# A change to a kernel

A Trainium2 kernel in Tile for eight cores. Each change is traced through the code before it is run; then its result is given, and at the end why.

## The inputs

From the reference program:

~~~python
D_MODEL = 1024
BATCH = 1
SEQ = 1024
DEPTH = 2
DEC_BATCH = 1
DEC_SEQ = 512
PAST_LEN = 128
HEAD_DIM = 64
CONV_WIDTH = D_MODEL // 2
CONV_K = 3
SWA_HEADS = D_MODEL // 128
SWA_KV_HEADS = SWA_HEADS // 4
WINDOW = 128
AX_HEADS = D_MODEL // 128
AX_KV_HEADS = AX_HEADS // 4
DIFF_HEADS = D_MODEL // 256
MEM_HEADS = 4
N_MEM = 256
GRID_W = 64
Q_BLOCK = 128
ROPE_THETA = 10000.0
EPS = 1e-6
NEG = -1e30
SWA_Q = SWA_HEADS * HEAD_DIM
SWA_KV = SWA_KV_HEADS * HEAD_DIM
AX_Q = AX_HEADS * HEAD_DIM
AX_KV = AX_KV_HEADS * HEAD_DIM
DIFF_QK = 2 * DIFF_HEADS * HEAD_DIM
DIFF_V = DIFF_HEADS * 2 * HEAD_DIM
MEM_WIDTH = MEM_HEADS * HEAD_DIM
MIX_WIDTH = CONV_WIDTH + SWA_Q + MEM_WIDTH
EVEN_SPLITS = (CONV_WIDTH, CONV_WIDTH, CONV_WIDTH, SWA_Q, SWA_KV, SWA_KV, MEM_WIDTH, MIX_WIDTH)
ODD_SPLITS = (AX_Q, AX_KV, AX_KV, DIFF_QK, DIFF_QK, DIFF_V, MEM_WIDTH, MIX_WIDTH)
IN_WIDTH = sum(EVEN_SPLITS)
N_EVEN = (DEPTH + 1) // 2
N_ODD = DEPTH // 2
_drawn_inputs = setup_float32
def setup_float32(seed: int = 0) -> dict:
    key = jax.random.key(0)
    ks = jax.random.split(key, 18)
    f32 = jnp.float32
    nrm = lambda k, shp, sc: jax.random.normal(k, shp, f32) * sc
    gain = lambda k, shp: 1.0 + 0.02 * jax.random.normal(k, shp, f32)
    return {
        'x_prompt': nrm(ks[0], (BATCH, SEQ, D_MODEL), 1.0),
        'x_sample': nrm(ks[1], (DEC_BATCH, DEC_SEQ, D_MODEL), 1.0),
        'mem_prompt': nrm(ks[2], (BATCH, N_MEM, D_MODEL), 1.0),
        'mem_sample': nrm(ks[3], (DEC_BATCH, N_MEM, D_MODEL), 1.0),
        'norm_g': gain(ks[4], (DEPTH, D_MODEL)),
        'w_in': nrm(ks[5], (DEPTH, D_MODEL, IN_WIDTH), D_MODEL ** -0.5),
        'w_out': nrm(ks[6], (DEPTH, MIX_WIDTH, D_MODEL), MIX_WIDTH ** -0.5),
        'mem_norm_g': gain(ks[7], (DEPTH, D_MODEL)),
        'w_mem_kv': nrm(ks[8], (DEPTH, D_MODEL, 2 * MEM_WIDTH), D_MODEL ** -0.5),
        'mem_qk_g': gain(ks[9], (DEPTH, 2, HEAD_DIM)),
        'conv_w': nrm(ks[10], (N_EVEN, CONV_K, CONV_WIDTH), CONV_K ** -0.5),
        'swa_qk_g': gain(ks[11], (N_EVEN, 2, HEAD_DIM)),
        'swa_sink': nrm(ks[12], (N_EVEN, SWA_HEADS), 0.5),
        'ax_qk_g': gain(ks[13], (N_ODD, 2, HEAD_DIM)),
        'diff_qk_g': gain(ks[14], (N_ODD, 2, HEAD_DIM)),
        'diff_lambda': nrm(ks[15], (N_ODD, 4, HEAD_DIM), 0.1),
        'diff_subln_g': gain(ks[16], (N_ODD, 2 * HEAD_DIM)),
    }
def setup_float32(seed=0):
    import zlib
    import numpy as np
    out = dict(_drawn_inputs(seed))
    spreads = {}
    factors = {'norm_g': 3.167,
     'mem_norm_g': 8.0,
     'mem_qk_g': 8.0,
     'swa_qk_g': 8.0,
     'swa_sink': 8.0,
     'ax_qk_g': 8.0,
     'diff_qk_g': 8.0,
     'diff_subln_g': 8.0}
    for name, (base, spread) in spreads.items():
        noise = np.random.default_rng([zlib.crc32(name.encode()), seed]).standard_normal(out[name].shape)
        drawn = base * np.exp(spread * noise) if base else spread * noise
        out[name] = __import__('jax').numpy.asarray(drawn.astype(out[name].dtype))
    for name, factor in factors.items():
        out[name] = (out[name] * factor).astype(out[name].dtype)
    return out
def setup_inputs():
    return {k: jnp.asarray(v).astype(jnp.bfloat16) for k, v in setup_float32(0).items()}
~~~

## The kernel

This version passes the check below. Parts that the changes do not touch are left out, as marked.

~~~python
import math
import ml_dtypes
import numpy as np
import concourse.bass as bass
from concourse import mybir, replica_groups as rg
from concourse.libnrt import PhysicalAddress
BF = mybir.dt.bfloat16
HF = mybir.dt.float16
F32 = mybir.dt.float32
AF = mybir.ActivationFunctionType
ALU = mybir.AluOpType
AX = mybir.AxisListType
GROUPS = [list(range(8))]
EPS = 1e-6
# ... lines 15 to 46 left out
        ps = np.arange(64) + 64 * c
# ... lines 48 to 75 left out
def kernel(tc, ins, outs):
    nc = tc.nc
    PE, V, S, G, SY = nc.tensor, nc.vector, nc.scalar, nc.gpsimd, nc.sync
# ... lines 79 to 85 left out
    with ExitStack() as es:
        cst = es.enter_context(tc.tile_pool(name="cst", bufs=1))
        wp = es.enter_context(tc.tile_pool(name="wp", bufs=6))
        wk = es.enter_context(tc.tile_pool(name="wk", bufs=2))
# ... lines 90 to 94 left out
        psS = pses.enter_context(tc.tile_pool(name="psS", bufs=2, space=bass.MemoryType.PSUM))
        psO = pses.enter_context(tc.tile_pool(name="psO", bufs=1, space=bass.MemoryType.PSUM))
        def pA(shape=(128, 512), dt=F32):
            return psA.tile(list(shape), dt, name="pA", tag="pA")
        def pG(shape=(128, 512), dt=F32):
            return psG.tile(list(shape), dt, name="pG", tag="pG")
# ... lines 101 to 118 left out
        S.dma_start(out=GrA[16:32, :], in_=ins["norm_g"][:, :].rearrange("l (k p) -> (l k) p", p=128))
        S.dma_start(out=GrA[32:48, :], in_=ins["mem_norm_g"][:, :].rearrange("l (k p) -> (l k) p", p=128))
# ... lines 121 to 128 left out
        perm1, perm2 = ca[:, 260:388], ca[:, 388:516]
# ... lines 130 to 136 left out
        def loadw(name, l, c0, c1, after=None):
# ... lines 138 to 184 left out
        def pow_neg_half(dst, src, n, rows=slice(0, 128)):
            if n < 3:
                G.tensor_tensor(dst, src, nhalf[rows, 0:n], ALU.pow)
                return
            y = wk.tile([128, 32], F32, name="nw", tag="nw", bufs=4)
            t = wk.tile([128, 32], F32, name="nt", tag="nt", bufs=4)
            yv, tv = y[rows, 0:n], t[rows, 0:n]
            V.tensor_scalar(yv.bitcast(mybir.dt.int32), src.bitcast(mybir.dt.int32), -0.5, 1595932665.0, ALU.mult, ALU.add)
            for it, (c0, c1) in enumerate(((-0.703952253, 0.703952253 * 2.38924456), (-0.5, 1.5))):
                V.tensor_tensor(tv, yv, yv, ALU.mult)
                V.scalar_tensor_tensor(tv, tv, c0, src, ALU.mult, ALU.mult)
                V.scalar_tensor_tensor(dst if it == 1 else yv, tv, c1, yv, ALU.add, ALU.mult)
# ... lines 197 to 218 left out
        ms.enter_context(tc.manual_schedule(engines={mybir.EngineType.DVE, mybir.EngineType.Pool}))
        to = norm_rows(XO, 128, "xo")
# ... lines 221 to 232 left out
        def mm8(ps, lhsT, rhs, n=8):
            for k in range(n):
                PE.matmul(ps, lhsT=lhsT(k), rhs=rhs(k), start=(k == 0), stop=(k == n - 1))
        def rstd_hilo(st, n, rows, a, b, nm_):
            v = wk.tile([128, 32], F32, name="hv", tag="hv", bufs=4)
# ... lines 238 to 245 left out
        def bcast_mm(ps, hi, lo, c0, cn, rows):
            m = 128 // cn
            for g in range(cn):
                for j, t_ in enumerate((hi, lo)):
                    PE.matmul(ps[m * g:m * g + m], lhsT=t_[0:rows, c0 + g:c0 + g + 1].to_broadcast([rows, m]),
                              rhs=ident[0:rows, 0:rows], start=(j == 0), stop=(j == 1))
        rq0 = rope_tab(sl["c196"], sl["s196"], 196, 0, "rq0", early)
        def mm8p(ps, w, j, rhs):
            for k in range(8):
                for g in range(2):
                    PE.matmul(ps[64 * g:64 * g + 64], lhsT=w[:, k, 256 * g + 64 * j:256 * g + 64 * j + 64], rhs=rhs(k),
                              start=(k == 0), stop=(k == 7))
# ... lines 258 to 266 left out
        P0, S0 = slice(1, 129), slice(131, 195)
# ... lines 268 to 274 left out
        def q_gemm(pr):
# ... lines 276 to 278 left out
            qb = early.tile([128, 2, 196], HF, name="qb", tag="qb", bufs=2)
            S.copy(qb[:], ps[:, :, :])
            sq = wk.tile([128, 2, 196], BF, name="sq", tag="sq")
# ... lines 282 to 303 left out
        q0 = q_gemm(0)
# ... lines 305 to 315 left out
        def mq_block(ps, w, base, rhs, n):
            for i in range(2):
                mm8(ps[:, i, :], lambda k: w[:, k, base + 128 * i:base + 128 * i + 128], rhs)
        mqT = [cst.tile([128, 2, 128], HF if l == 0 else BF, name=f"mqT{l}") for l in range(2)]
        mqbd = [cst.tile([128, 2, 128], HF if l == 0 else BF, name=f"mqbd{l}") for l in range(2)]
        def mq_evac(l, ps, st, pc, sc):
            n = ps.shape[2]
            G.memset(mqbd[l][:], 0.0)
            sq = wk.tile([128, 2, 196], BF, name="sq", tag="sq")
            S.activation(sq[:, :, 0:n], ps, AF.Square)
            S.copy(mqT[l][:], ps[:, :, pc])
            for g in range(2):
                h = slice(64 * g, 64 * g + 64)
                V.tensor_copy(mqbd[l][h, :, 64 * g:64 * g + 64], ps[h, :, sc])
            for i in range(2):
                head_stats(st, sq[:, i, 0:n], 16 + 2 * i, pc, sc)
        ps = pG((128, 2, 196))
# ... lines 333 to 335 left out
            v = wk.tile([128, 32], F32, name="hv", tag="hv", bufs=4)
# ... lines 337 to 341 left out
        scl0 = cst.tile([128, 32], F32, name="scl0")
# ... lines 343 to 369 left out
        _, khi, klo = rstd_hilo(kst[:, 0:12], 12, 128, 1.0 / 64, EPS, "k0")
# ... lines 371 to 404 left out
        def evac(dst, src):
            evn[0] += 1
            if evn[0] % 2:
                S.copy(dst, src)
            else:
                V.tensor_copy(dst, src)
        def small(n=4, nm_="sm"):
            return wk.tile([128, n], F32, name=nm_, tag=nm_, bufs=4)
# ... lines 413 to 479 left out
        def mem_v():
            mvp = pG((128, 256))
            for l in range(2):
                mm8(mvp[64 * l:64 * l + 64, :], lambda k: mT[l][:, k, :], lambda k: wm[l][:, k, 256:512])
            S.copy(msend[:, 256:512], mvp[:, :])
            mst = pA((64, 8))
# ... lines 486 to 488 left out
        def mem_send():
            mhi, mlo = mem_rs
            mbc = pA((128, 4, 64))
            for i in range(4):
                bcast_mm(mbc[:, i, :], mhi, mlo, 2 * i, 2, 64)
# ... lines 494 to 499 left out
            for l in range(2):
# ... lines 501 to 504 left out
                if l == 0:
                    wo[0] = cst.tile([128, 10, 1024], BF, name="wo", tag="wo")
                    G.tensor_copy(wo[0][:, :, 0:1], mall[:, 0, 0:10].unsqueeze(2))
# ... lines 508 to 510 left out
        def swa_prompt(u):
            P = wk.tile([128, 4, 384], HF, name="P", tag="P")
            sm, bias = small(4, "sum"), small(4, "bias")
            for jj in range(2):
                j = 2 * u + jj
                sp = [psS.tile([128, 512], F32, name="S", tag="S") for _ in range(2)]
                for g in range(2):
                    PE.matmul(sp[g][:, 0:384], lhsT=qT0[G_[g], j, :], rhs=kT0[G_[g], 0:384], start=True, stop=True)
                softmax_masked([sp[g][:, 0:384] for g in range(2)], P, 384, scl0[:, 2 * j:2 * j + 2], 2 * jj, sl["mp"], nskj[:, j, :], bias, sm)
                yield
            sink_sums(sm, bias, skj[:, 2 * u:2 * u + 2, :])
            D = diags(sm, 4)
            yield
            yield from swa_pv(P, D, [(i, 128 * i, 128) for i in range(3)],
                              lambda O, g: gated(0, slice(4 + 2 * u, 6 + 2 * u), G_[g], O[G_[g], :].rearrange("p (a b c) -> p a b c", a=2, b=2)[:, :, g, :],
                                                 P0, slice(0, 128)))
        def swa_sample():
            P = wk.tile([128, 4, 384], HF, name="P", tag="P")
            sm, bias = small(4, "sum"), small(4, "bias")
            for jj in range(2):
                sp = [psS.tile([128, 512], F32, name="S", tag="S") for _ in range(2)]
                for i in range(2):
                    PE.matmul(sp[i][:, 0:320], lhsT=qbd0[:, 2 * jj + i, :], rhs=kT0[:, 384:704], start=True, stop=True)
                softmax_masked([t[:, 0:320] for t in sp], P, 320, scl0[:, 20 + 2 * jj:22 + 2 * jj], 2 * jj, sl["ms"],
                               nsks[:, 2 * jj:2 * jj + 2], bias, sm)
                yield
            sink_sums(sm, bias, sks[:])
            D = diags(sm, 4)
            yield
            yield from swa_pv(P, D, [(3, 0, 128), (4, 128, 64), (5, 192, 128)],
                              lambda O, g: gated(0, slice(4, 8), G_[g], O[G_[g], :].rearrange("p (a b c) -> p a b c", a=4, b=2)[:, :, g, :],
                                                 S0, slice(128, 192)))
        def swa_pv(P, D, tiles, fin):
            O, PTs = None, []
            for i in range(4):
                if i < 3:
                    vt, a0, n = tiles[i]
                    T = pA((128, 4, 128))
                    for s_ in range(4):
                        PE.matmul(T[0:n, s_, :], lhsT=P[:, s_, a0:a0 + n], rhs=D[:, s_, :], start=True, stop=True)
                    PT = wk.tile([128, 4, 128], HF, name="PT", tag="PT", bufs=3)
                    evac(PT[0:n], T[0:n])
                    PTs.append(PT)
                if i:
                    if O is None:
                        O = psO.tile([128, 512], F32, name="O", tag="O")
                    vt, a0, n = tiles[i - 1]
                    PE.matmul(O[:, :], lhsT=v0[0:n, vt, :], rhs=PTs[i - 1][0:n].rearrange("p a b -> p (a b)"), start=(i == 1), stop=(i == 3))
                if i == 3:
# ... lines 560 to 570 stand in the diff
                for g in range(2):
                    s_ = 2 * t_ + g
                    softmax(sp[g][:, 0:256], P[:, s_, 0:256], 256, scl[:, 16 + s_:17 + s_], s_, nmax, bias, sm)
                yield
            D = diags(sm, 4)
# ... lines 576 to 614 stand in the diff
                              start=(kt == 0), stop=(kt == 1))
            for g in range(2):
                gated(l, slice(8, 10), G_[g], O[G_[g], :, g, :], zq, slice(128, 192))
        wz0c = loadw("w_in", 0, 3584, 3840)
        wgc = loadw("w_in", 0, 512, 1024)
        whc = loadw("w_in", 0, 1024, 1536)
        wgb = loadw("w_in", 0, 0, 512)
        def z0_tiles(tiles, w, paired, c0):
            ps = pG((128, 2, 196))
            for i in range(2):
                c = tiles[i] - c0
                if paired:
                    mm8p(ps[:, i, :], w, c, hr)
                else:
                    mm8(ps[:, i, :], lambda k: w[:, k, 128 * c:128 * c + 128], hr)
                if i == 1:
                    z_tile(0, ps, 196, list(tiles))
                yield
        def conv(u):
            def gemm(w):
                ps = pG((128, 2, 196))
                for i in range(2):
                    t_ = 2 * u + i
                    mm8(ps[:, i, :], lambda k: w[:, k, 128 * t_:128 * t_ + 128], hr)
                    if i == 0:
                        yield
                return ps
            gcp = yield from gemm(wgc)
            gcs = early.tile([128, 2, 196], F32, name="gcs", tag="gcs", bufs=1)
            S.copy(gcs[:], gcp[:])
            yield
            hcp = yield from gemm(whc)
# ... lines 647 to 649 left out
            for i in range(2):
                t_ = 2 * u + i
                S.activation(cv[:, i, 1:195], inner[:, i, 1:195], AF.Copy, scale=gc[52 + t_])
                V.scalar_tensor_tensor(cv[:, i, 1:195], inner[:, i, 0:194], gc[48 + t_], cv[:, i, 1:195], ALU.mult, ALU.add)
                V.scalar_tensor_tensor(cv[:, i, 1:195], inner[:, i, 2:196], gc[56 + t_], cv[:, i, 1:195], ALU.mult, ALU.add)
            yield
            gbp = yield from gemm(wgb)
# ... lines 657 to 659 left out
            V.tensor_tensor(yT[0][:, t2, 0:128], gz[:, :, P0], cv[:, :, P0], ALU.mult)
            V.tensor_tensor(yT[0][:, t2, 128:192], gz[:, :, S0], cv[:, :, S0], ALU.mult)
            yield
        wo = [None, None]
        def load_wo(l):
            w = ins["w_out"]
            if wo[l] is None:
                wo[l] = cst.tile([128, 10, 1024], BF, name="wo", tag="wo")
# ... lines 668 to 675 left out
        def wo0_first(u):
            wo0[u] = ps = pG((128, 2, 192))
# ... lines 678 to 681 left out
        x1T = cst.tile([128, 8, 192], BF, name="x1T")
        hp = cst.tile([128, 8, 192], BF, name="hp")
        sq1 = early.tile([128, 8, 192], BF, name="sq1")
        def fillers():
            mem_k()
            yield
            mem_v()
            yield
            yield from z0_tiles((4, 5), wz0b, True, 4)
            mem_send()
            yield
            yield from z0_tiles((6, 7), wz0b, True, 4)
            yield from z0_tiles((8, 9), wz0c, False, 8)
            yield from z0_tiles((0, 1), wz0a, False, 0)
            yield from z0_tiles((2, 3), wz0a, False, 0)
            yield from conv(0)
            yield from conv(1)
            for u in range(3):
                wo0_first(u)
                yield
# ... lines 702 to 708 stand in the diff
                for _ in range(2 if si < 3 else 1):
                    next(fl, None)
            for st in (d, e, fl):
                for _ in st:
                    pass
        wdk1 = loadw("w_in", 1, 1280, 1792)
        wkv1 = loadw("w_in", 1, 512, 768)
        wdv1 = loadw("w_in", 1, 1792, 2304)
        wmq1 = loadw("w_in", 1, 2304, 2560)
        wz1c = loadw("w_in", 1, 3584, 3840)
        wdq1 = loadw("w_in", 1, 768, 1280)
        for u in range(4):
# ... lines 721 to 730 left out
            S.activation(x1T[:, 2 * u:2 * u + 2, :], ps[:], AF.Copy, scale=0.5)
            for i in range(2):
                f = 2 * u + i
                V.tensor_scalar(hp[:, f, :], x1T[:, f, :], gc[24 + f], None, ALU.mult)
            S.activation(sq1[:, 2 * u:2 * u + 2, :], x1T[:, 2 * u:2 * u + 2, :], AF.Square)
        xst = psO.tile([128, 2], F32, name="xst", tag="O")
# ... lines 737 to 742 left out
        late = es.enter_context(tc.tile_pool(name="late", bufs=1, reuse_waits="tile"))
        yT[1] = late.tile([128, 10, 192], BF, name="yT1")
        zs[1] = late.tile([128, 10, 192], BF, name="zs1")
        ev = cst.tile([128, 2], F32, name="ev")
        V.tensor_scalar(ev[:], xst[:, 0:2], 1.0 / 1024, EPS, ALU.mult, ALU.add)
        rx = cst.tile([128, 2], F32, name="rx")
        pow_neg_half(rx[:], ev[:], 2)
        rxh = cst.tile([128, 2], BF, name="rxh")
        rxl = cst.tile([128, 2], BF, name="rxl")
        V.tensor_copy(rxh[:], rx[:])
        V.tensor_tensor(rxl[:], rx[:], rxh[:], ALU.subtract)
        e1 = cst.tile([128, 2], F32, name="e1")
        e64 = cst.tile([128, 2], F32, name="e64")
        V.tensor_scalar(e1[:], ev[:], EPS, None, ALU.mult)
        V.tensor_scalar(e64[:], ev[:], 64 * EPS, None, ALU.mult)
        rkx = rope_tab(sl["cax"], sl["sax"], 192, 3, "rkx", late)
        rkd = rope_tab(sl["c192"], sl["s192"], 192, 5, "rkd", late)
        hr1 = lambda k: hp[:, k, :]
        ck = late.tile([128, 1536], BF, name="ck")
# ... lines 762 to 764 left out
        one = late.tile([128, 128], BF, name="one")
        G.memset(one[:], 1.0)
        VA, VD = 130, 129
# ... lines 768 to 770 left out
        kvs = late.tile([128, KW], HF, name="kvs")
        vvs = late.tile([128, VWS], HF, name="vvs")
        PP, SS = slice(0, 128), slice(128, 192)
        def rstd_rows(st, a, eps2):
            v = wk.tile([128, 2, 16], F32, name="rv", tag="rv", bufs=2)
            for i in range(2):
                V.tensor_scalar(v[:, i, :], st[:, i, 0:16], a, eps2[:, i:i + 1], ALU.mult, ALU.add)
            r = wk.tile([128, 2, 16], F32, name="rr", tag="rr", bufs=2)
            pow_neg_half(r[:].rearrange("p a b -> p (a b)"), v[:].rearrange("p a b -> p (a b)"), 32)
            hl = wk.tile([128, 2, 2, 16], BF, name="hl", tag="hl", bufs=2)
            V.tensor_copy(hl[:, :, 0, :], r[:])
            V.tensor_tensor(hl[:, :, 1, :], r[:], hl[:, :, 0, :], ALU.subtract)
            tp = pA((32, 192), BF)
            PE.transpose(tp[:, 0:128], hl[:, 0, :, :].rearrange("p a b -> p (a b)"), ident)
            PE.transpose(tp[:, 128:192], hl[0:64, 1, :, :].rearrange("p a b -> p (a b)"), ident[0:64, 0:64])
            sT = wk.tile([32, 192], BF, name="sT", tag="sT", bufs=2)
            S.copy(sT[:], tp[:, :])
            return sT
        def tok_stats(st, sq, t_):
            PE.matmul(st[:, 0, 2 * t_:2 * t_ + 2], lhsT=sq[:, PP], rhs=ind, start=True, stop=True)
            PE.matmul(st[0:64, 1, 2 * t_:2 * t_ + 2], lhsT=sq[:, SS], rhs=ind, start=True, stop=True)
        def rope_raw(raw, m, tabs, pm):
            ab = []
            for i in range(2):
                t = late.tile([128, 2, 192], BF, name=f"rp{i}", tag=f"rp{i}", bufs=2)
                V.tensor_tensor(t[:, 0:m, :], raw, tabs[i][:].unsqueeze(1).to_broadcast([128, m, 192]), ALU.mult)
                ab.append(t)
            rp = pA((128, 2, 192))
            PE.matmul(rp[:, 0:m, :], lhsT=ident, rhs=ab[0][:, 0:m, :], start=True, stop=False)
            PE.matmul(rp[:, 0:m, :], lhsT=pm, rhs=ab[1][:, 0:m, :], start=False, stop=True)
            o_ = late.tile([128, 2, 192], F32, name="rps", tag="rps", bufs=4)
            S.copy(o_[:, 0:m, :], rp[:, 0:m, :])
            return o_
        def rope_scale(dst, rps, m, sT, t0):
            bc = pA((128, 2, 192))
            for i in range(m):
                PE.matmul(bc[:, i, :], lhsT=sel(t0 + i), rhs=sT[:], start=True, stop=True)
            V.tensor_tensor(dst, rps[:, 0:m, :], bc[:, 0:m, :], ALU.mult)
        kstat = psO.tile([128, 2, 16], F32, name="kstat", tag="O")
        V.memset(kstat[:], 64.0)
        kb1 = late.tile([128, 5, 192], BF, name="kb1")
        krs = []
        for grp in ((0,), (1, 2), (3, 4)):
            ps = pG((128, 2, 192))
            m = len(grp)
            for i, t_ in enumerate(grp):
                if t_ == 0:
                    mm8(ps[:, i, :], lambda k: wkv1[:, k, 0:128], hr1)
                else:
                    mm8(ps[:, i, :], lambda k: wdk1[:, k, 128 * (t_ - 1):128 * t_], hr1)
            t0 = grp[0]
            S.copy(kb1[:, t0:t0 + m, :], ps[:, 0:m, :])
            sq = wk.tile([128, 2, 196], BF, name="sq", tag="sq")
            S.activation(sq[:, 0:m, 0:192], ps[:, 0:m, :], AF.Square)
            for i, t_ in enumerate(grp):
                tok_stats(kstat, sq[:, i, 0:192], t_)
            krs.append(rope_raw(kb1[:, t0:t0 + m, :], m, rkx if t0 == 0 else rkd, perm2 if t0 == 0 else perm1))
        ksT = rstd_rows(kstat, 1.0 / 64, e1)
# ... lines 829 to 831 left out
        ps = pG()
        for k in range(8):
            PE.matmul(ps[:, 0:128], lhsT=hp[:, k, 0:128], rhs=wkv1[:, k, 128:256], start=(k == 0), stop=(k == 7))
        for k in range(8):
            PE.matmul(ps[:, 128:512], lhsT=hp[:, k, 0:128], rhs=wdv1[:, k, 0:384], start=(k == 0), stop=(k == 7))
        S.activation(vp[:, 0:VA].rearrange("p (g d) -> p g d", d=65)[:, :, 0:64], ps[:, 0:128].rearrange("p (g d) -> p g d", d=64),
                     AF.Copy, scale=rx[:, 0:1])
        S.activation(vp[:, VA:VA + 3 * VD].rearrange("p (g d) -> p g d", d=VD)[:, :, 0:128],
                     ps[:, 128:512].rearrange("p (g d) -> p g d", d=128), AF.Copy, scale=rx[:, 0:1])
        ps = pG()
        for k in range(8):
            PE.matmul(ps[:, 0:128], lhsT=hp[:, k, 0:128], rhs=wdv1[:, k, 384:512], start=(k == 0), stop=(k == 7))
        S.activation(vp[:, VA + 3 * VD:VA + 3 * VD + 128], ps[:, 0:128], AF.Copy, scale=rx[:, 0:1])
        ps = pG((128, 320))
        for k in range(8):
            PE.matmul(ps[0:64, 0:128], lhsT=hp[:, k, 128:192], rhs=wkv1[:, k, 128:256], start=(k == 0), stop=(k == 7))
        for k in range(8):
            PE.matmul(ps[0:64, 128:320], lhsT=hp[:, k, 128:192], rhs=wdv1[:, k, 0:192], start=(k == 0), stop=(k == 7))
        for k in range(8):
            PE.matmul(ps[64:128, 0:320], lhsT=hp[:, k, 128:192], rhs=wdv1[:, k, 192:512], start=(k == 0), stop=(k == 7))
        S.activation(vvs[:, VW:VWS], ps[:, 0:320], AF.Copy, scale=rx[:, 1:2])
        kd = kvs[:, 0:960].rearrange("p (t n) -> p t n", n=192)
        for i, (t0, m) in enumerate(((0, 1), (1, 2), (3, 2))):
            rope_scale(kd[:, t0:t0 + m, :], krs[i], m, ksT, t0)
        kva = late.tile([128, 8, KW], HF, name="kva")
        vva = late.tile([128, 8, VWS], HF, name="vva")
# ... lines 858 to 861 left out
        wq1 = loadw("w_in", 1, 0, 512)
# ... lines 863 to 879 left out
        for t_ in range(5):
            G.tensor_copy(KS[:, t_, :, :], kva[:, :, 192 * t_ + 128:192 * t_ + 192])
        KSf = KS[:].rearrange("p t r n -> p t (r n)")
        wo[1] = cst.tile([128, 10, 1024], BF, name="wo", tag="wo")
        G.tensor_copy(wo[1][:, :, 0:1], kva[:, 0, 0:10].unsqueeze(2))
        load_wo(1)
        qst1 = psO.tile([128, 2, 2, 16], F32, name="qst1", tag="O")
        V.memset(qst1[:], 64.0)
# ... lines 888 to 911 stand in the diff
                if t_ < 4:
                    mm8p(ps[:, i, :], wz1a, t_, hzr)
# ... lines 914 to 950 stand in the diff
            V.tensor_tensor_reduce(lj[:], lamv[:, 128 * i:128 * i + 64], lamv[:, 128 * i + 64:128 * i + 128], 1.0, 0.0,
                                   ALU.mult, ALU.add, l2[:, i:i + 1])
        le = cst.tile([128, 2], F32, name="le")
        S.activation(le[:], l2[:], AF.Exp)
        nlam = cst.tile([128, 1], F32, name="nlam")
        V.tensor_tensor(nlam[:], le[:, 1:2], le[:, 0:1], ALU.subtract)
        V.tensor_scalar(nlam[:], nlam[:], -LAMBDA_INIT, None, ALU.add)
        gsub = cst.tile([128, 1], F32, name="gsub")
        V.tensor_scalar(gsub[:], gc[10], 1.0 - LAMBDA_INIT, None, ALU.mult)
        pses.close()
        psM = es.enter_context(tc.tile_pool(name="psM", bufs=2, space=bass.MemoryType.PSUM, reuse_waits="tile"))
        psB = es.enter_context(tc.tile_pool(name="psB", bufs=4, space=bass.MemoryType.PSUM, reuse_waits="tile"))
        psP = es.enter_context(tc.tile_pool(name="psP", bufs=2, space=bass.MemoryType.PSUM, reuse_waits="tile"))
        def pB(shape=(128, 512), dt=F32):
            return psB.tile(list(shape), dt, name="pB", tag="pB")
        zng = [late.tile([128, 128], BF, name=f"ng{i}") for i in range(4)]
# ... lines 967 to 969 left out
        def neg_rows(nm, n, dup):
            if n == 4:
                src = late.tile([128, 128], BF, name="ng", tag="ng4", bufs=2)
# ... lines 973 to 980 left out
            tp = pB((128, 128), BF)
# ... lines 982 to 985 left out
        def max_half(tq, ktile, hf, nm, cols):
            sp = [psM.tile([128, 512], F32, name="M", tag="M") for _ in range(2)]
            for g in range(2):
                PE.matmul(sp[g][:, :], lhsT=qh[G_[g], tq, PP],
                          rhs=kva[G_[g], 4 * hf:4 * hf + 4, 192 * ktile:192 * ktile + 128], start=True, stop=True)
            for g in range(2):
                rmax(nm[:, hf, cols[g]:cols[g] + 1], sp[g][:, :])
# ... lines 993 to 995 left out
        def max_smp(tq, ktile, nm, col):
            sp = psM.tile([128, 512], F32, name="M", tag="M")
            PE.matmul(sp[:, :], lhsT=qbd1[:, tq, :], rhs=KSf[:, ktile, :], start=True, stop=True)
            rmax(nm[:, col:col + 1], sp[:, :])
        def small2(n, nm_):
            return wk.tile([128, n], F32, name=nm_, tag=nm_, bufs=3)
        def ptile():
            return late.tile([128, 2, 512], HF, name="PX", tag="PX", bufs=3)
        class Ax:
            def __init__(self, smp):
                self.smp = smp
                if smp:
                    self.nm = small2(4, "nms")
                    self.tasks = [lambda j=j: max_smp(j, 0, self.nm, j) for j in range(4)]
                    self.steps, self.n, self.tok = 2, 64, SS
                else:
                    self.nm = wk.tile([128, 2, 8], F32, name="nma", tag="nma", bufs=1)
                    self.tasks = [lambda j=j, hf=hf: max_half(j, 0, hf, self.nm, (j, 4 + j)) for j in range(4) for hf in range(2)]
                    self.steps, self.n, self.tok = 8, 128, PP
            def prep(self):
                n = self.n
                tp = neg_rows(self.nm[:, 0:4] if self.smp else max_join(self.nm), 4, self.smp)
                self.nb = nb = late.tile([128, 4, n], BF, name=f"nb{n}")
                if self.smp:
                    for g in range(2):
                        V.tensor_tensor(nb[G_[g]], tp[G_[g], 64 * g:64 * g + 64].unsqueeze(1).to_broadcast([64, 4, 64]),
                                        blk4[G_[g], :, 0:64], ALU.mult)
                else:
                    V.tensor_tensor(nb[:], tp[:, :].unsqueeze(1).to_broadcast([128, 4, 128]), blk4, ALU.mult)
            def T(self, i):
                PT, nb = ptile(), self.nb
                if self.smp:
                    T = [pB((128, 2, 256)), pB((128, 2, 256))]
# ... lines 1029 to 1038 left out
                else:
                    T = [pB(), pB()]
# ... lines 1041 to 1047 left out
            def PV(self, i, PT):
                if i == 0:
                    self.O = [psP.tile([128, 4, 65], F32, name="Oa", tag="O") for _ in range(2)]
                O = self.O
                if self.smp:
                    for u in range(2):
                        kt = 2 * i + u
                        for g in range(2):
                            for j in range(4):
                                PE.matmul(O[g][0:64, j, :], lhsT=PT[:, g, 256 * u + 64 * j:256 * u + 64 * j + 64],
                                          rhs=VS[:, kt, 65 * g:65 * g + 65], start=(kt == 0 and j == 0), stop=(kt == 3 and j == 3))
                else:
                    for g in range(2):
                        for j in range(4):
                            PE.matmul(O[g][:, j, :], lhsT=PT[:, g, 128 * j:128 * j + 128], rhs=vva[:, i, 65 * g:65 + 65 * g],
                                      start=(i == 0 and j == 0), stop=(i == 7 and j == 3))
                if i == self.steps - 1:
                    n = self.n
                    self.on = on = late.tile([128, 4, 2, 64], BF, name="on", tag="on", bufs=2)
                    for g in range(2):
                        r = small2(4, "axr")
                        V.reciprocal(r[0:n, :], O[g][0:n, :, 64])
                        V.tensor_tensor(on[0:n, :, g, :], O[g][0:n, :, 0:64], r[0:n, :].unsqueeze(2).to_broadcast([n, 4, 64]), ALU.mult)
            def fin(self):
                n = self.n
                tp = pB((128, 4, n), BF)
# ... lines 1074 to 1076 left out
        ob = [late.tile([128, 4, 128], BF, name=f"ob{b}") for b in range(2)]
        class Diff:
            def __init__(self, h, smp):
# ... lines 1080 to 1084 left out
                else:
                    self.steps = 2
                    self.nm = wk.tile([128, 2, 2], F32, name=f"nmd{h}", tag=f"nmd{h}", bufs=1)
                    self.tasks = [lambda hf=hf: max_half(4 + h, 1 + h, hf, self.nm, (0, 1)) for hf in range(2)]
            def prep(self):
                tp = neg_rows(self.nm[:, 0:1] if self.smp else max_join(self.nm), 1, self.smp)
                self.nT = wk.tile([128, 128], BF, name="nT", tag="nT", bufs=4)
                S.copy(self.nT[:], tp[:, :])
            def T(self, c):
                h, nT = self.h, self.nT
                PT = ptile()
                T = [pB((128, 4, 128)), pB((128, 4, 128))]
                w = 64 if self.smp else 128
                Tv = [t[:, :, :].rearrange("p a b -> p (a b)")[:, 0:4 * w].rearrange("p (a b) -> p a b", a=4) for t in T]
                for a in range(2):
                    src = nT[G_[a], w * a:w * a + w] if self.smp else nT[G_[a], :]
                    PE.matmul(Tv[a], lhsT=one[G_[a], :], rhs=src.unsqueeze(1).to_broadcast([64, 4, w]), start=True, stop=False)
                for i in range(4):
                    for a in range(2):
                        if self.smp:
                            kk, qq = KSf[G_[a], 1 + h, 128 * i:128 * i + 128], qh[G_[a], 4 + h, SS]
                        else:
                            kk, qq = kva[G_[a], 4 * c + i, 192 * (1 + h):192 * (1 + h) + 128], qh[G_[a], 4 + h, PP]
                        PE.matmul(Tv[a][:, i, :], lhsT=kk, rhs=qq, start=False, stop=(i == 3))
                for a in range(2):
                    S.activation(PT[:, a, 0:4 * w], Tv[a].rearrange("p a b -> p (a b)"), AF.Exp)
                return PT
            def PV(self, c, PT):
                h = self.h
                if c == 0:
                    self.O = psP.tile([128, 2, VD], F32, name="Od", tag="O")
                O = self.O
                if self.smp:
                    for a in range(2):
                        for i in range(4):
                            PE.matmul(O[0:64, a, :], lhsT=PT[:, a, 64 * i:64 * i + 64], rhs=VS[:, i, VA + VD * h:VA + VD * h + VD],
                                      start=(i == 0 and a == 0), stop=(i == 3 and a == 1))
                    self.out(1, O, 64)
                    return
                for a in range(2):
                    for i in range(4):
                        kt = 4 * c + i
                        PE.matmul(O[:, a, :], lhsT=PT[:, a, 128 * i:128 * i + 128],
                                  rhs=vva[:, kt, VA + VD * h:VA + VD * h + VD],
                                  start=(kt == 0 and a == 0), stop=(kt == 7 and a == 1))
                if c == 1:
                    self.out(0, O, 128)
            def out(self, b, O, n):
                r = small2(2, "dfr")
# ... lines 1134 to 1140 stand in the diff
                S.activation(junk[0:n, :], d[0:n, :], AF.Square, accum_out=ss[0:n, :])
                vv, rr = small2(1, "dv"), small2(1, "dr")
                G.tensor_scalar(vv[0:n, :], ss[0:n, :], 1.0 / 128, EPS, ALU.mult, ALU.add)
                pow_neg_half(rr[0:n, :], vv[0:n, :], 1, slice(0, n))
                G.tensor_scalar(ob[b][0:n, self.h, :], d[0:n, :], rr[0:n, 0:1], None, ALU.mult)
            def fin(self):
                h = self.h
                n, t_ = (64, SS) if self.smp else (128, PP)
                tp = pB((128, 128), BF)
                PE.transpose(tp[:, 0:n], ob[int(self.smp)][0:n, h, :], ident[0:n, 0:n])
                V.scalar_tensor_tensor(yT[1][:, 4 + h, t_], tp[:, 0:n], gsub[:, 0:1], zs[1][:, 4 + h, t_], ALU.mult, ALU.mult)
        os_ = late.tile([128, 1536], BF, name="os")
        o0, o1 = outs
        oall = [None] * 3
        def wo_smp():
            ps = pB()
            for n in range(2):
                for i, k in enumerate(KO):
                    PE.matmul(ps[G_[n], :], lhsT=yT[1][:, k, SS], rhs=wo[1][:, k, 512 * n:512 * n + 512], start=(i == 0), stop=False)
                for f in range(4):
                    PE.matmul(ps[G_[n], 128 * f:128 * f + 128], lhsT=x1T[:, 4 * n + f, SS], rhs=ident2, start=False, stop=(f == 3))
            S.activation(os_[:, 1024:1536], ps[:, :], AF.Copy, scale=0.5)
        def wo_prompt(n, ks, first, last):
            if first:
                wops[n] = psM.tile([128, 512], F32, name="M", tag="M")
                for f in range(4):
                    PE.matmul(wops[n][:, 128 * f:128 * f + 128], lhsT=x1T[:, 4 * n + f, PP], rhs=ident2, start=(f == 0), stop=False)
            for i, k in enumerate(ks):
                PE.matmul(wops[n][:, :], lhsT=yT[1][:, k, PP], rhs=wo[1][:, k, 512 * n:512 * n + 512], start=False,
                          stop=(last and i == len(ks) - 1))
            if last:
                S.activation(os_[:, 512 * n:512 * n + 512], wops[n][:, :], AF.Copy, scale=0.5)
        def to_root(pieces):
            for i in pieces:
                oall[i] = wp.tile([128, 8, 512], BF, name="w", tag="w")
            with tc.collective(replica_groups=GROUPS, shared_outs=[oall[i][:] for i in pieces], sems=len(pieces)) as cc:
                for j, i in enumerate(pieces):
                    for arm in tc.SwitchCoreId([mybir.EngineType.Pool]):
# ... lines 1179 to 1183 left out
                                      pid=root.pnc, routing_id=root.rid, dma_engine_mask=masks[r])
                        if r == 0:
                            cc.wait_inc(cc.sems[j], sum(m_.bit_count() for m_ in masks), acquire=[oall[i][:]])
        KO = [8, 9, 4, 5, 6, 7, 0, 1, 2, 3]
        wops = [None, None]
        units = [Diff(0, False), Diff(0, True), Diff(1, True), Diff(2, True), Diff(3, True), Ax(True),
                 Diff(1, False), Diff(2, False), Diff(3, False), Ax(False)]
        tsteps = [(u, i) for u in units for i in range(u.steps)]
# ... lines 1192 to 1197 stand in the diff
                    tasks[done][1]()
                    done += 1
            def need(ui):
                return sum(len(u.tasks) for u in units[:ui + 1])
            for si, (u, i) in enumerate(tsteps):
                ui = units.index(u)
                if si == 0:
                    run_tasks(2)
                    z1_pair(2, pB)
# ... lines 1207 to 1209 left out
                if fins and fins[0][0] <= si:
                    fins.pop(0)[1].fin()
                PT = u.T(i)
                if si in (1, 3, 5):
                    z1_pair({1: 3, 3: 0, 5: 1}[si], pB)
                if si == 12:
                    wo_smp()
                if ui == 9 and i in (2, 4, 6):
                    if i < 6:
                        wo_prompt(i // 2 - 1, [8, 9, 4, 5], True, False)
                    else:
# ... lines 1221 to 1226 stand in the diff
                if pend:
                    pu, pi, pp = pend.pop(0)
                    pu.PV(pi, pp)
# ... lines 1230 to 1235 stand in the diff
            for _, u in fins:
                u.fin()
        for n in range(2):
            wo_prompt(n, [0, 1, 2, 3], False, True)
        to_root((2, 0, 1))
        with tc.If(pid == 0):
            for n in range(2):
                SY.dma_start(out=o1[0, :, 512 * n:512 * n + 512].rearrange("(r p) c -> p r c", r=8), in_=oall[2][G_[n]])
            for i in range(2):
                SY.dma_start(out=o0[0, :, 512 * i:512 * i + 512].rearrange("(r p) c -> p r c", r=8), in_=oall[i][:])
~~~

## The check

Each version is built for the chip and then run in the instruction-level simulator with its race detector on. The run must end, and the outputs must be finite and agree with the reference within bounds. A version can fail by a data race, a semaphore race, a deadlock, NaN or inf, wrong values, a read of memory that it has not written, or a refusal by the build. The simulator fills memory that was never written with NaN and refuses most reads of bytes that still belong to an earlier tile. Tile gives a tile its slot at its first write; tiles of one tag take their slots in the order in which the code first writes them, while other ready work may be reordered; a deadlock over slots is found when the kernel is built.

## Change 1, to the kernel above

~~~diff
--- before.py
+++ after.py
@@ -560,11 +560,11 @@
                     for g in range(2):
                         fin(O, g)
                 yield
-        def mem_prompt(l, scl, zp):
+        def mem_prompt(l, scl, zp, pools):
             P = wk.tile([128, 4, 384], HF, name="P", tag="P")
             nmax, sm, bias = small(4, "nmax"), small(4, "sum"), small(4, "bias")
             for t_ in range(2):
-                sp = [psS.tile([128, 512], F32, name="S", tag="S") for _ in range(2)]
+                sp = [pools[0]() for _ in range(2)]
                 for g in range(2):
                     PE.matmul(sp[g][:, 0:256], lhsT=mqT[l][G_[g], t_, :],
                               rhs=mall[G_[g], :, l * 128 + t_ * 64:l * 128 + t_ * 64 + 32], start=True, stop=True)
@@ -576,39 +576,39 @@
             yield
             PTs = []
             for kt in range(2):
-                T = pA((128, 4, 128))
+                T = pools[1]((128, 4, 128))
                 for s_ in range(4):
                     PE.matmul(T[:, s_, :], lhsT=P[:, s_, 128 * kt:128 * kt + 128], rhs=D[:, s_, :], start=True, stop=True)
                 PT = wk.tile([128, 4, 128], HF, name="PT", tag="PT", bufs=3)
-                evac(PT[:], T[:])
+                (evac if l == 0 else S.copy)(PT[:], T[:])
                 PTs.append(PT)
                 yield
-            O = psO.tile([128, 2, 2, 128], F32, name="O", tag="O")
+            O = pools[2]([128, 2, 2, 128])
             for t_ in range(2):
                 for kt in range(2):
                     PE.matmul(O[:, t_, :, :], lhsT=MV[:, l, 0, kt, 128 * t_:128 * t_ + 128], rhs=PTs[kt][:, 2 * t_:2 * t_ + 2, :],
                               start=(kt == 0), stop=(kt == 1))
             for g in range(2):
                 gated(l, slice(8, 10), G_[g], O[G_[g], :, g, :], zp, slice(0, 128))
-        def mem_sample(l, scl, zq):
+        def mem_sample(l, scl, zq, pools):
             P = wk.tile([128, 4, 384], HF, name="P", tag="P")
             nmax, sm, bias = small(4, "nmax"), small(4, "sum"), small(4, "bias")
             for t_ in range(2):
-                sp = psS.tile([128, 512], F32, name="S", tag="S")
+                sp = pools[0]()
                 PE.matmul(sp[:, 0:256], lhsT=mqbd[l][:, t_, :],
                           rhs=mall[:, :, l * 128 + t_ * 64 + 32:l * 128 + t_ * 64 + 64], start=True, stop=True)
                 softmax(sp[:, 0:256], P[:, t_, 0:256], 256, scl[:, 28 + t_:29 + t_], t_, nmax, bias, sm)
             yield
             D = diags(sm, 2)
             yield
-            T = pA((128, 2, 2, 128))
+            T = pools[1]((128, 2, 2, 128))
             for kt in range(2):
                 for s_ in range(2):
                     PE.matmul(T[:, kt, s_, :], lhsT=P[:, s_, 128 * kt:128 * kt + 128], rhs=D[:, s_, :], start=True, stop=True)
             PT = wk.tile([128, 4, 128], HF, name="PT", tag="PT", bufs=3)
-            evac(PT[:], T[:].rearrange("p a b c -> p (a b) c"))
-            yield
-            O = psO.tile([128, 2, 2, 64], F32, name="O", tag="O")
+            (evac if l == 0 else S.copy)(PT[:], T[:].rearrange("p a b c -> p (a b) c"))
+            yield
+            O = pools[2]([128, 2, 2, 64])
             for t_ in range(2):
                 for kt in range(2):
                     PE.matmul(O[:, t_, :, :], lhsT=MV[:, l, 1, kt, 128 * t_:128 * t_ + 128], rhs=PT[:, 2 * kt + t_, :],
@@ -702,7 +702,8 @@
         with tc.manual_schedule(engines={mybir.EngineType.PE}):
             fl = fillers()
             a, b, c = swa_prompt(0), swa_prompt(1), swa_sample()
-            d, e = mem_prompt(0, scl0, P0), mem_sample(0, scl0, S0)
+            pools = (lambda: psS.tile([128, 512], F32, name="S", tag="S"), pA, lambda sh: psO.tile(sh, F32, name="O", tag="O"))
+            d, e = mem_prompt(0, scl0, P0, pools), mem_sample(0, scl0, S0, pools)
             order = [a, a, b, b] + [a] * 5 + [c, c] + [b] * 5 + [d, d] + [c, d, c, c, c, e, c, d, d, e, d, e, e]
             for si, st in enumerate(order):
                 next(st, None)
@@ -888,24 +889,11 @@
         qh = late.tile([128, 8, 192], HF, name="qh")
         qbd1 = late.tile([128, 8, 128], HF, name="qbd1")
         G.memset(qbd1[:], 0.0)
-        rb = pA((128, 192))
-        bcast_mm(rb[:, 0:128], rxh, rxl, 0, 1, 128)
-        bcast_mm(rb[:, 128:192], rxh, rxl, 1, 1, 64)
-        hz = late.tile([128, 8, 192], HF, name="hz")
-        for u in range(2):
-            V.tensor_tensor(hz[:, 4 * u:4 * u + 4, :], hp[:, 4 * u:4 * u + 4, :], rb[:, :].unsqueeze(1).to_broadcast([128, 4, 192]), ALU.mult)
-        ps = pG((128, 2, 192))
-        mq_block(ps, wmq1, 0, hr1, 192)
-        mst1 = pA((128, 32))
-        V.memset(mst1[:], 1.0)
-        mq_evac(1, ps, mst1, PP, SS)
-        scl1 = cst.tile([128, 32], F32, name="scl1")
-        v = wk.tile([128, 32], F32, name="hv", tag="hv", bufs=4)
-        V.tensor_scalar(v[:, 0:20], mst1[:, 0:20], e64[:, 0:1], None, ALU.add)
-        V.tensor_scalar(v[:, 20:32], mst1[:, 20:32], e64[:, 1:2], None, ALU.add)
-        pow_neg_half(scl1[:], v[:], 32)
         hzr = lambda k: hz[:, k, :]
         def z1_pair(u, pool=pG):
+            for _ in z1_halves(u, pool):
+                pass
+        def z1_halves(u, pool=pG):
             ps = pool((128, 2, 192))
             for i in range(2):
                 t_ = 2 * u + i
@@ -914,37 +902,74 @@
                 else:
                     wz, c = (wz1b, t_ - 4) if t_ < 8 else (wz1c, t_ - 8)
                     mm8(ps[:, i, :], lambda k: wz[:, k, 128 * c:128 * c + 128], hzr)
+                if i == 0:
+                    yield
             z_tile(1, ps, 192, [2 * u, 2 * u + 1])
-        z1_pair(4)
-        for _ in mem_prompt(1, scl1, PP):
-            pass
-        for _ in mem_sample(1, scl1, SS):
-            pass
+            yield
+        hz = late.tile([128, 8, 192], HF, name="hz")
         rqd = rope_tab(sl["c192"], sl["s192"], 192, 4, "rqd", late)
         rqx = rope_tab(sl["cax"], sl["sax"], 192, 2, "rqx", late)
-        for hf in (1, 0):
-            qraw = []
+        qps, qraw = {}, {}
+        def q1_halves(pr):
+            ps = pG((128, 2, 192))
+            for i in range(2):
+                t_ = 2 * pr + i
+                if t_ < 4:
+                    mm8p(ps[:, i, :], wq1, t_, hr1)
+                else:
+                    mm8(ps[:, i, :], lambda k: wdq1[:, k, 128 * (t_ - 4):128 * (t_ - 3)], hr1)
+                if i == 0:
+                    yield
+            qb = late.tile([128, 2, 192], BF, name="qb1", tag="qb1", bufs=2)
+            S.copy(qb[:], ps[:, :, :])
+            sq = wk.tile([128, 2, 196], BF, name="sq", tag="sq")
+            S.activation(sq[:, :, 0:192], ps[:, :, :], AF.Square)
+            qps[pr] = qb, sq
+            yield
+        def q1_post(pr):
+            qb, sq = qps[pr]
+            for i in range(2):
+                tok_stats(qst1[:, pr // 2, :, :], sq[:, i, 0:192], 2 * pr + i)
+            qraw[pr] = rope_raw(qb[:], 2, rqx if pr < 2 else rqd, perm2 if pr < 2 else perm1)
+        def q1_scale(hf, qsT):
             for pr in (2 * hf, 2 * hf + 1):
-                ps = pG((128, 2, 192))
-                for i in range(2):
-                    t_ = 2 * pr + i
-                    if t_ < 4:
-                        mm8p(ps[:, i, :], wq1, t_, hr1)
-                    else:
-                        mm8(ps[:, i, :], lambda k: wdq1[:, k, 128 * (t_ - 4):128 * (t_ - 3)], hr1)
-                qb = late.tile([128, 2, 192], BF, name="qb1", tag="qb1", bufs=2)
-                S.copy(qb[:], ps[:, :, :])
-                sq = wk.tile([128, 2, 196], BF, name="sq", tag="sq")
-                S.activation(sq[:, :, 0:192], ps[:, :, :], AF.Square)
-                for i in range(2):
-                    tok_stats(qst1[:, hf, :, :], sq[:, i, 0:192], 2 * pr + i)
-                qraw.append(rope_raw(qb[:], 2, rqx if pr < 2 else rqd, perm2 if pr < 2 else perm1))
-            qsT = rstd_rows(qst1[:, hf, :, :], 1.0, e64)
-            for i in range(2):
-                pr = 2 * hf + i
-                rope_scale(qh[:, 2 * pr:2 * pr + 2, :], qraw[i], 2, qsT, 2 * pr)
+                rope_scale(qh[:, 2 * pr:2 * pr + 2, :], qraw[pr], 2, qsT, 2 * pr)
             for g in range(2):
                 G.tensor_copy(qbd1[G_[g], 4 * hf:4 * hf + 4, 64 * g:64 * g + 64], qh[G_[g], 4 * hf:4 * hf + 4, SS])
+        with tc.manual_schedule(engines={mybir.EngineType.PE}):
+            rb = pA((128, 192))
+            bcast_mm(rb[:, 0:128], rxh, rxl, 0, 1, 128)
+            bcast_mm(rb[:, 128:192], rxh, rxl, 1, 1, 64)
+            for u in range(2):
+                V.tensor_tensor(hz[:, 4 * u:4 * u + 4, :], hp[:, 4 * u:4 * u + 4, :], rb[:, :].unsqueeze(1).to_broadcast([128, 4, 192]), ALU.mult)
+            for pr in (2, 3):
+                for _ in q1_halves(pr):
+                    pass
+            q1_post(2)
+            ps = pG((128, 2, 192))
+            mq_block(ps, wmq1, 0, hr1, 192)
+            q1_post(3)
+            z4 = z1_halves(4)
+            next(z4)
+            mst1 = pA((128, 32))
+            V.memset(mst1[:], 1.0)
+            mq_evac(1, ps, mst1, PP, SS)
+            scl1 = cst.tile([128, 32], F32, name="scl1")
+            v = wk.tile([128, 32], F32, name="hv", tag="hv", bufs=4)
+            V.tensor_scalar(v[:, 0:20], mst1[:, 0:20], e64[:, 0:1], None, ALU.add)
+            V.tensor_scalar(v[:, 20:32], mst1[:, 20:32], e64[:, 1:2], None, ALU.add)
+            next(z4)
+            q0 = q1_halves(0)
+            next(q0)
+            qsT = rstd_rows(qst1[:, 1, :, :], 1.0, e64)
+            next(q0)
+            q1_scale(1, qsT)
+            pow_neg_half(scl1[:], v[:], 32)
+            for _ in q1_halves(1):
+                pass
+            q1_post(0)
+            q1_post(1)
+            q1_scale(0, rstd_rows(qst1[:, 0, :, :], 1.0, e64))
         lj = wk.tile([128, 64], F32, name="lj", tag="lj")
         l2 = cst.tile([128, 2], F32, name="l2")
         for i in range(2):
@@ -1134,7 +1159,7 @@
                 V.reciprocal(r[0:n, :], O[0:n, :, 128])
                 V.tensor_tensor(r[0:n, 1:2], r[0:n, 1:2], nlam[0:n, :], ALU.mult)
                 d = late.tile([128, 128], F32, name="dd", tag="dd", bufs=2)
-                V.tensor_scalar(d[0:n, :], O[0:n, 0, 0:128], r[0:n, 0:1], None, ALU.mult)
+                S.activation(d[0:n, :], O[0:n, 0, 0:128], AF.Copy, scale=r[0:n, 0:1])
                 V.scalar_tensor_tensor(d[0:n, :], O[0:n, 1, 0:128], r[0:n, 1:2], d[0:n, :], ALU.mult, ALU.add)
                 junk = late.tile([128, 128], BF, name="jk", tag="jk", bufs=2)
                 ss = small2(1, "dss")
@@ -1192,6 +1217,11 @@
         tasks = [(ui, t) for ui, u in enumerate(units) for t in u.tasks]
         with tc.manual_schedule(engines={mybir.EngineType.PE}):
             done, pend, fins = 0, [], []
+            pools = (lambda: psM.tile([128, 512], F32, name="M", tag="M"), pB, lambda sh: psP.tile(sh, F32, name="Om", tag="O"))
+            def mem1():
+                yield from mem_prompt(1, scl1, PP, pools)
+                yield from mem_sample(1, scl1, SS, pools)
+            mem = mem1()
             def run_tasks(upto):
                 nonlocal done
                 while done < min(upto, len(tasks)):
@@ -1221,6 +1251,8 @@
                         for n in range(2):
                             wo_prompt(n, [6, 7], False, False)
                 run_tasks(min(done + 1, 2 + (24 * (si + 1)) // 13))
+                if si != 8:
+                    next(mem, None)
                 if i == u.steps - 1 and ui + 1 < len(units):
                     run_tasks(need(ui + 1))
                     units[ui + 1].prep()
@@ -1230,6 +1262,7 @@
                     if pi == pu.steps - 1:
                         fins.append((si + 3, pu))
                 pend.append((u, i, PT))
+            assert next(mem, 0) == 0
             pu, pi, pp = pend.pop(0)
             pu.PV(pi, pp)
             fins.append((0, pu))
~~~

### Trace

1. Hunks in diff order.
 - `mem_prompt`/`mem_sample` gain `pools`: score tiles, `T` and `O` come from callables, and for `l == 1` the `PT` evacuation is `S.copy`.
 - Layer 0 passes `(psS "S", pA, psO "O")`.
 - The layer 1 preparation is recut: `z1_halves`, `q1_halves`, `q1_post` and `q1_scale` run under a PE manual schedule. Tags touched include pA, pG, `sq`, `qb1`, `rp0/rp1`, `rps`, `hv`, and the `qst1` halves.
 - The layer 1 memory attention leaves that place.
 - `Diff.out`: the first product moves from V to ACT.
 - The tail loop gets generator `mem1` with `psM "M"`, `pB` and `psP "O"`, advanced once per `si` except 8, plus an assert.

2. Layer 0. The lambdas build the same pool, tag and shape as the removed lines. `d, e` hold `pools` as a bound argument, so the later rebinding of `pools` does not reach them. `evac` is still chosen for `l == 0`. Equivalent.

3. `qst1` sits in `psO`, `bufs=1`, tag "O". Does another tile ask for that slot while it lives? The layer 1 `O` tiles now come from `psP` after `pses.close()`, so no printed "O" tile follows `qst1` in `psO`. Closed by `pools = (lambda: psM.tile(...), pB, lambda sh: psP.tile(...))`.

4. pG with PE in program order. `q1_halves(2)` and `(3)` each end with ACT reads of `ps`. Then `mq_block` fills a pG tile, and `next(z4)` writes a second one, in code order before `mq_evac` reads the first, so with two slots it need not wait for those reads. The `psG` size line is left out. However, `fillers` runs `wo0_first(u)` for `u` in 0..2 and stores each tile in `wo0[u]`; the PSUM result is only drained in the later `for u in range(4)` loop, so under in-order PE three are held together. At least three slots therefore exist. `q0` starts after the second `next(z4)` has run `z_tile`, when the mq tile has also been read. No cycle.

5. pA in the same block. `rb` is freed by the `hz` products, each `rp` by `S.copy`, `mst1` by the two `V.tensor_scalar` lines, `tp` by `S.copy(sT[:], ...)`, and `bc` by the product into `qh`. `mst1` is opened after `q1_post(3)` and drained before `rstd_rows`. Each release is written before the next pA request, so even one slot would suffice.

6. SBUF rotation. `sq` has two slots in `wk`: pr 2 and pr 3 fill them; `q1_post(2)` and `q1_post(3)` read both; `mq_evac` takes one and drains it through `head_stats`. Then pr 0 and pr 1 take two, read by `q1_post(0)` and `(1)`. At most two are live. `qb1` (`bufs=2`) follows the same pattern. `rps` (`bufs=4`) holds two per half, scaled in `q1_scale`. The `v` of tag `hv` waits until `pow_neg_half(scl1[:], v[:], 32)`; `rstd_rows` uses `rv`, `rr` and `hl`, so nothing rotates over it.

7. Indices. Pr 2 and 3 give `t_` 4..7 and columns 8..15 of `qst1[:, 1]`; pr 0 and 1 give columns 0..7 of `qst1[:, 0]`. `rstd_rows(qst1[:, 1])` comes after both posts of that half, and `V.memset(qst1[:], 64.0)` covers the unread columns. `q1_scale` uses `t0 = 2 * pr`, matching the old loop. The per-token factors for `qbd1` are unchanged.

8. Bits in a bank. Could splitting a tile into halves clear a live sum? Per the Trainium skill's PSUM page, a first matmul clears the written bits of the whole bank over its quadrants, but leaves the data. In `q1_halves` and `z1_halves`, the `i = 0` group has stopped before `i = 1` starts, and work between the halves goes to other tiles, hence other banks. In `Om`, the `t_ = 0` group ends before `t_ = 1` starts. Safe.

9. Weights. Layer 1 columns 0..3840 split into nine blocks; the first six loads are `wdk1, wkv1, wdv1, wmq1, wz1c, wdq1`. `wq1` reuses the slot of `wdk1`, drained by the k GEMM. Two blocks remain (`wz1a`, `wz1b`; load lines left out), which fall on `wkv1` and `wdv1`, both read before. `wmq1`, `wz1c` and `wdq1` are thus not displaced by these three loads before the moved GEMMs.

10. Generator bookkeeping. `next(z4)` twice and `next(q0)` twice each reach a `yield`, because both generators end in one; no StopIteration escapes. `hz` is bound before any call of `hzr`, and its V products precede `z1_halves(4)`.

11. `mem1` trips. `mem_prompt`: scores `t_=0`, scores `t_=1`, `diags`, `kt=0`, `kt=1` make five yields. The sixth `next` does `O`, `gated`, then both sample score tiles. The seventh is `diags`, the eighth `T`, the ninth `O` and `gated`, which exhausts it. `si` 0..7 give eight, 8 is skipped, `si = 9` gives the ninth. The final `next(mem, 0)` returns 0, so the assert holds.

12. Step positions. The prompt Diff has 2 steps; the sample Diff's count is left out, but its `PV` makes `O` and calls `self.out` in one call, so 1. Thus D0 is `si` 0-1, four samples 2-5, `Ax(True)` 6-7, D1..D3 8-13, `Ax(False)` 14-21.

13. `psP`, two slots. Does `Om` ever meet two open tiles?
 - At `si = 5`, `Om` is written before `PV` of D2s. Earlier tiles (D0p, D0s, D1s) have all been passed to `out`.
 - At `si = 7`, `PV` of Ax step 0 opens both `Oa` tiles, read out in `PV` of step 1 at `si = 8`. A memory step at 8 would come before that `PV`; of the trips after the sixth only the ninth needs a slot, and `if si != 8` moves it to 9.
 - At `si = 9`, `Om` takes a slot that the `on` products free; then D1p opens its `Od` in the other.
 No slot waits on a later PE instruction.

14. `psM`, two slots. Each score pair is written and read by `softmax` within one trip, and the `max_half` pairs likewise by `rmax`. The long-lived `wops` start at `si` 16 and 18, after the ninth trip. `pB` has four slots and holds only tiles drained at once: `T`, `fin`, `neg_rows`, `z1_pair`, `wo_smp`, memory `T`. Banks total 2 + 4 + 2 = 8, and `Om` at 2 x 2 x 128 x 4 bytes is exactly 2048, one bank.

15. Consumers. `wo_smp` at `si = 12` reads `yT[1][:, 8:10, SS]`, written at `si = 9`. `Ax(True)` ends `PV` at 8 and gets `fin` at 11. `wo_prompt(…, [8, 9, 4, 5], …)` first runs at `si = 16`, after the prompt `gated` of `si = 5`. `zs[1]` tiles 8 and 9 come from `z1_halves(4)`, before all of it. `scl1` is complete before the loop.

16. The bodies of `softmax`, `diags` and `gated`, and the tiles `mall` and `MV`, are left out. The moved calls use the same names on them, and `wk` stays open at `es` level; nothing printed closes their storage.

17. `Diff.out`. `S.activation(d, O[0:n, 0, 0:128], AF.Copy, scale=r[0:n, 0:1])`: ACT may read PSUM and take a per-partition scale by the Trainium skill's ScalarE page. `r` column 0 comes from the reciprocal, while V then changes only column 1. V and ACT both read the `O` bank, and a same-bank pair raises a collision if simultaneous. Within a tensor, Tile serializes same-bank accesses of two engines, and the following V operation also needs `d` from ACT.

18. Forecast: no fault found. The riskiest new access is `Om` in `psP` among the open `Oa` pair; `if si != 8` closes it. What remains is the unseen helper bodies. The version should pass.

Verdict before the run: it passes the check (chance of passing: 86 in 100).

### Result

The version passed the check.

## Why change 1 passed

A near version deadlocked:

~~~text
concourse.bass_interp.DeadlockException: Deadlock detected!
Tile Om_2772 (needed by I-2773, InstMatmult from kernel.py::614) is waiting for a slot of tag 'O' of pool 'psP' (bufs=2); all of that tag's slots are held by Oa_2724, Oa_2725.
If the tiles on a line above must be live at the same time, raise bufs= for their tag or give some of them another tag.
Core 0, ins I-2774, InstMatmult from kernel.py::614 deadlocked waiting for instruction I-2773, InstMatmult from kernel.py::614 to start in instruction I-2774
Core 0, ins I-2775, InstMatmult from kernel.py::614 deadlocked waiting for instruction I-2774, InstMatmult from kernel.py::614 to start in instruction I-2775
[cut]
~~~

From that version to this one:

~~~diff
--- before.py
+++ after.py
@@ -1252,5 +1252,6 @@
                             wo_prompt(n, [6, 7], False, False)
                 run_tasks(min(done + 1, 2 + (24 * (si + 1)) // 13))
-                next(mem, None)
+                if si != 8:
+                    next(mem, None)
                 if i == u.steps - 1 and ui + 1 < len(units):
                     run_tasks(need(ui + 1))
~~~

The easiest place to break is the last trip of `mem1`, where `mem_sample` takes `Om` from `psP` (tag "O", two slots) while PE runs in written order.

At `si = 7`, `PV` of the first `Ax(True)` step opens both `Oa` tiles. They are read out only in `PV` of the second step, which the loop writes at `si = 8`, after the `next(mem, None)` line. `if si != 8` skips that step, so the ninth advance falls on `si = 9`, after the matmuls and `on` products that let both `Oa` go. The slot is then free without any later PE instruction.

Without that line, the nine advances are `si` 0 to 8. The ninth writes `Om` with its slots held by the `Oa` pair, whose release needs matmuls queued behind it on PE. The near version's message states just this: `Om_2772` waits for tag 'O' of `psP` (bufs=2), "held by Oa_2724, Oa_2725", at the matmul I-2773.

The rule comes from the message and the code: a tile waits for a slot at its first write, and an in-order engine cannot pass that write. The two versions differ only in `if si != 8`. The sixth advance, at `si = 5`, meets only `Diff` tiles already given to `out`. A chip run was not run.

The trace in hindsight. The forecast was right. Step 13 decided it: both `Oa` tiles open at `si = 7`, the ninth advance wants a slot, and `if si != 8` moves it to 9. The near version's message confirms that step's pair. Recounted: nine advances, sample `Diff` units at `si` 2 to 5, `Ax(True)` at 6 and 7, 2 + 4 + 2 = 8 banks, 2048 bytes. One wording in step 7 is wrong: the columns that `V.memset(qst1[:], 64.0)` covers are those the matmuls leave unwritten, not unread ones, since `rstd_rows` reads `st[:, i, 0:16]`; its conclusion stands. 

Steps 4 (size of `psG`, the drain of `wo0`), 9 (the `wz1a` and `wz1b` loads), 12 (the one step of a sample `Diff`, inferred from `PV`) and 16 (helper bodies) rested on left-out lines. The pass settles for the simulator that none of them breaks the build or the values; it settles nothing about the chip.

To carry over. When work that takes a slot is interleaved into a loop whose PE order is fixed, count the advances to find the trip at which each new tile is first written, and check that no slot it needs is held by tiles whose last matmuls are written later on that same engine.
